# A change to a kernel

A Trainium2 kernel in Tile. Each change is traced through the code before it is run; then its result is given, and at the end why.

## The inputs

From the reference program:

~~~python
D_MODEL = 1024
BATCH = 1
SEQ = 1024
DEPTH = 1
DEC_BATCH = 1
DEC_SEQ = 64
PAST_LEN = 1024
CHUNK = 64
EPS = 1e-6
N_BRANCH = 3
POOL_WINDOWS = (2, 4, 8, 16)
POOL_GROUPS = 4
POOL_GW = D_MODEL // 8
D_A = POOL_GROUPS * POOL_GW
POOL_HIST = 16 - 1
SGU_LEN = 128
SGU_GROUPS = 4
D_B = D_MODEL // 2
SGU_GW = D_B // SGU_GROUPS
GLA_HEADS = 4
GLA_DK = D_MODEL // 2 // GLA_HEADS
GLA_DV = D_MODEL // GLA_HEADS
D_CK = GLA_HEADS * GLA_DK
D_CV = GLA_HEADS * GLA_DV
GLA_RANK = 16
GLA_NORMALIZER = 16.0
GLA_BLOCK = CHUNK // 4
SPLIT_SIZES = (D_A, D_A, D_B, D_B, D_B, D_CK, D_CK, D_CV, D_CV, GLA_RANK, N_BRANCH * D_MODEL)
D_IN = 2 * D_A + 3 * D_B + 2 * D_CK + 2 * D_CV + GLA_RANK + N_BRANCH * D_MODEL
kernel_name = "hybrid_pool_sgu_gla_streaming_step"
_drawn_inputs = setup_inputs
def setup_inputs(seed: int = 0) -> dict:
    key = jax.random.key(seed)
    ks = jax.random.split(key, 26)
    nrm = lambda k, shape, s: jax.random.normal(k, shape, jnp.float32) * s
    D = D_MODEL
    return {
        "x_prompt": nrm(ks[0], (BATCH, SEQ, D), 1.0),
        "x_sample": nrm(ks[1], (DEC_BATCH, DEC_SEQ, D), 1.0),
        "state_pool": nrm(ks[2], (DEPTH, DEC_BATCH, POOL_HIST, D_A), 1.0),
        "state_gla": nrm(ks[3], (DEPTH, DEC_BATCH, GLA_HEADS, GLA_DK, GLA_DV), 1.0),
        "c_prompt": nrm(ks[4], (BATCH, D), 1.0),
        "c_sample": nrm(ks[5], (DEC_BATCH, D), 1.0),
        "ada_w": nrm(ks[6], (DEPTH, D, 3 * D), 0.3 * D ** -0.5),
        "ada_b": nrm(ks[7], (DEPTH, 3 * D), 0.1),
        "pre_norm_g": 1.0 + nrm(ks[8], (DEPTH, D), 0.05),
        "post_norm_g": 1.0 + nrm(ks[9], (DEPTH, D), 0.05),
        "w_in": nrm(ks[10], (DEPTH, D, D_IN), D ** -0.5),
        "pool_w": nrm(ks[11], (DEPTH, POOL_GROUPS, POOL_GW, POOL_GW), POOL_GW ** -0.5),
        "pool_scale": 1.0 + nrm(ks[12], (DEPTH, D_A), 0.1),
        "sgu_norm_g": 1.0 + nrm(ks[13], (DEPTH, D_B), 0.05),
        "sgu_w": nrm(ks[14], (DEPTH, SGU_GROUPS, SGU_LEN, SGU_LEN), SGU_LEN ** -0.5),
        "sgu_b": 1.0 + nrm(ks[15], (DEPTH, SGU_GROUPS, SGU_LEN), 0.1),
        "gla_wa2": nrm(ks[16], (DEPTH, GLA_RANK, D_CK), GLA_RANK ** -0.5),
        "gla_ba": nrm(ks[17], (DEPTH, D_CK), 0.1),
        "gla_norm_g": 1.0 + nrm(ks[18], (DEPTH, GLA_DV), 0.05),
        "w_oa": nrm(ks[19], (DEPTH, D_A, D), D_A ** -0.5),
        "w_ob": nrm(ks[20], (DEPTH, D_B, D), D_B ** -0.5),
        "w_oc": nrm(ks[21], (DEPTH, D_CV, D), D_CV ** -0.5),
        "w_out": nrm(ks[22], (DEPTH, D, D), D ** -0.5),
    }
def setup_inputs(seed=0):
    import zlib
    import numpy as np
    out = dict(_drawn_inputs(seed))
    spreads = {}
    factors = {'state_pool': 5.544,
     'post_norm_g': 5.346,
     'pool_scale': 5.594,
     'sgu_b': 5.31,
     'gla_norm_g': 8.0}
    for name, (base, spread) in spreads.items():
        noise = np.random.default_rng([zlib.crc32(name.encode()), seed]).standard_normal(out[name].shape)
        drawn = base * np.exp(spread * noise) if base else spread * noise
        out[name] = __import__('jax').numpy.asarray(drawn.astype(out[name].dtype))
    for name, factor in factors.items():
        out[name] = (out[name] * factor).astype(out[name].dtype)
    return out
~~~

## The kernel

This version passes the check below. Parts that the changes do not touch are left out, as marked.

~~~python
from contextlib import ExitStack
import concourse.bass as bass
import concourse.tile as tile
from concourse import mybir
from concourse._compat import with_exitstack
F32 = mybir.dt.float32
F32R = mybir.dt.float32r
BF16 = mybir.dt.bfloat16
U8 = mybir.dt.uint8
AF = mybir.ActivationFunctionType
ALU = mybir.AluOpType
AX = mybir.AxisListType
PSUM = bass.MemoryType.PSUM
P = 128
D = 1024
KB = D // P
TH = 512
NS = 64
SH = NS // 2
PC = TH + SH
CH = PC // 2
EPS = 1e-6
HIST = 15
LEVELS = (64, 32, 16, 8, 4, 2, 1)
WINDOWS = (2, 4, 8, 16)
O_A, O_GA, O_U, O_VB, O_GB = 0, 512, 1024, 1536, 2048
O_Q, O_K, O_VC, O_GC, O_ZLR, O_GM = 2560, 3072, 3584, 4608, 5632, 5648
UC = 256
BLK = PC + 16
AHEAD = 400
LATER = 1
N3 = 43
NCF = P + 64 + P
@with_exitstack
def tile_hybrid_pool_sgu_gla_step(
    ctx: ExitStack,
    tc: tile.TileContext,
    x_prompt,
    x_sample,
# ... lines 40 to 61 left out
    cst_mask,
    y_prompt,
    y_sample,
    new_pool_prompt,
    new_gla_prompt,
    new_pool_sample,
    new_gla_sample,
    new_sgu_v_sample,
):
    nc = tc.nc
    act, dve, pool, pe, sp = nc.scalar, nc.vector, nc.gpsimd, nc.tensor, nc.sync
    adaw, win, woa, wob, woc, wout = ada_w[0], w_in[0], w_oa[0], w_ob[0], w_oc[0], w_out[0]
    cpool = ctx.enter_context(tc.tile_pool(name="cpool", bufs=1))
    mpool = ctx.enter_context(tc.tile_pool(name="mpool", bufs=1))
    bpool = ctx.enter_context(tc.tile_pool(name="bpool", bufs=1))
    dpool = ctx.enter_context(tc.tile_pool(name="dpool", bufs=1, space=bass.MemoryType.DRAM))
    first = ExitStack()
    c1pool = first.enter_context(tc.tile_pool(name="c1pool", bufs=1))
    serial = [0]
    cur = {}
    def nm(base):
        serial[0] += 1
        return f"{base}_{serial[0]}"
    def const(shape, dt, name):
        return cpool.tile(shape, dt, name=name, tag=name, bufs=1)
    def const1(shape, dt, name, bufs=1):
        return c1pool.tile(shape, dt, name=nm(name), tag=name, bufs=bufs)
    def dram(shape, name):
        return dpool.tile(shape, F32, name=name, tag=name, bufs=1)
    def blk(name="blk", dt=F32):
        return cur["blk"](name, dt)
    def stage(name, dt):
        return bpool.tile([P, BLK], dt, name=nm(name), tag="s", bufs=9)
    def extra(name, dt=F32):
        return bpool.tile([P, PC], dt, name=nm(name), tag="x", bufs=8)
    cur["blk"] = extra
    roles = {}
    def role(name, lane="", dt=F32):
        n = roles[name]
        return cur["p2"].tile([P, PC], dt, name=nm(name), tag=name + lane, bufs=n)
    def small(n, lane="a"):
        return mpool.tile([P, 8], F32, name=nm("sm"), tag="small" + lane, bufs=14)
    def scratch(lane="a"):
        return mpool.tile([P, 512], BF16, name=nm("scr"), tag="scr" + lane, bufs=1)
    def apsum(lane=""):
        return cur["aps"].tile([P, 512], F32, name=nm("aps"), tag="aps" + lane, bufs=cur["naps"])
    def spsum():
        return cur["sps"].tile([P, 2, 512], F32, name=nm("sps"), tag="sps", bufs=cur["nsps"])
    def halves(ap):
        return ap.rearrange("p (c n) -> p c n", c=2)
    cf = const([P, NCF], F32, "cf")
    one = cf[:, 0:P]
    recip = cf[:, P : P + 64].rearrange("p (g w) -> p g w", g=4)
    ident = cf[:, P + 64 :]
    rows = extra("rows")[:58, 0:P]
    cols = const([P, 58], F32, "cols")
    for dst, src in (
        (rows[38:46, :], c_prompt),
        (rows[46:54, :], c_sample),
        (rows[0:24, :], ada_b),
        (rows[24:32, :], pre_norm_g),
        (rows[32:36, :], pool_scale),
        (rows[36:38, :], gla_norm_g),
        (rows[54:58, :], sgu_norm_g),
    ):
        sp.dma_start(dst, src.rearrange("o (r c) -> (o r) c", c=P))
    sp.dma_start(cf, cst_f32)
    bar = extra("bar")[:4, 0:P]
    sp.dma_start(bar, gla_ba.rearrange("o (r c) -> (o r) c", c=P))
    nhalf = const([P, 8], F32, "nhalf")
    dve.memset(nhalf, -0.5)
    ba_col = const([P, 4], F32, "ba_col")
    pscale = const([P, 4], F32, "pscale")
    glag = const([P, 2], F32, "glag")
    th_c = const([P, 16], F32, "th_c")
    ccv = const([P, 16], F32, "ccv")
    cc = const([P, KB, 2], F32, "cc")
    cc4 = const([P, KB, 4], F32R, "cc4")
    mod_a = const([P, KB, 2], F32, "mod_a")
# ... lines 141 to 143 left out
    def columns():
        ps = apsum()
# ... lines 146 to 148 left out
        dve.tensor_copy(ba_col, ps[:, 64:68])
        dve.tensor_scalar(pscale, cols[:, 32:36], 0.5, None, op0=ALU.mult)
        dve.tensor_scalar(glag, cols[:, 36:38], 0.5 * P ** -0.5, None, op0=ALU.mult)
        act.activation(th_c, cols[:, 38:54], AF.Tanh, scale=0.5)
        dve.scalar_tensor_tensor(ccv, th_c, 1.0, cols[:, 38:54], op0=ALU.add, op1=ALU.mult)
        dve.tensor_scalar(
            cc, ccv.rearrange("p (s k) -> p k s", s=2), 0.5, None, op0=ALU.mult
        )
        dve.tensor_copy(cc4[:, :, 0:2], cc)
        dve.tensor_sub(cc4[:, :, 2:4], cc, cc4[:, :, 0:2].bitcast(F32))
    def rstd_of(dst, ss, n, scale, rowsn=P):
        dve.tensor_scalar(dst[:rowsn, :n], ss, scale, EPS, op0=ALU.mult, op1=ALU.add)
        pool.tensor_tensor(dst[:rowsn, :n], dst[:rowsn, :n], nhalf[:rowsn, :n], op=ALU.pow)
    z_q = [dram([P, 2 * PC], f"z_q{i}") for i in range(4)]
    z_k = [dram([P, 2 * PC], f"z_k{i}") for i in range(4)]
    z_bc = [dram([P, 2 * TH], f"z_bc{i}") for i in range(4)]
# ... lines 165 to 175 left out
    def put_later(dst, src):
        later.append([LATER, dst, src])
    def tick(steps=1):
        for e in later:
            e[0] -= steps
        while later and later[0][0] <= 0:
            _, dst, src = later.pop(0)
            sp.dma_start(dst, src)
    def store(dst, pc, t):
        put_later(dst[:, pc * PC : (pc + 1) * PC], t)
    def x_src(i):
        return x_sample[0] if i == 8 else x_prompt[0, i * P : (i + 1) * P, :]
    def y_dst(i):
        return y_sample[0] if i == 8 else y_prompt[0, i * P : (i + 1) * P, :]
    xs = []
    def x_load_norm():
        for i in (8, 0, 1, 2, 3, 4, 5, 6, 7):
            m = NS if i == 8 else P
            xt = [hblk("x", F32), hblk("x", F32)]
            for j in range(2):
                sp.dma_start(xt[j][:m, 0:512], x_src(i)[:, j * 512 : (j + 1) * 512])
            ss = small(2)
            for j in range(2):
# ... lines 199 to 204 left out
            for j in range(2):
                dve.tensor_scalar(
                    xt[j][:m, 0:512], xt[j][:m, 0:512], r[:m, 0:1], None, op0=ALU.mult
                )
            if i == 8:
# ... lines 210 to 212 left out
    def hblk(name, dt=F32R):
        return cur["hpool"].tile([P, PC], dt, name=nm(name), tag="h", bufs=56)
    def split(src, dst, hi_eng, lo_eng):
        hi, lo = dst
        if hi_eng is act:
            act.copy(hi, src)
        else:
            hi_eng.tensor_copy(hi, src)
        lo_eng.tensor_sub(lo, src, hi.bitcast(F32))
    Hb = {n: [None] * 4 for n in ("B11", "B21", "B22", "T1", "T2", "T3", "T4")}
    def late(name, dt=F32):
        return const1([P, 512], dt, "late", 4)
    xst = late("xst").rearrange("p (k n) -> p k n", k=KB)
    def x_sample_t(xt):
        ps = apsum()
        for k in range(KB):
            pe.transpose(
                ps[:, k * NS : (k + 1) * NS],
                xt[k // 4][:NS, (k % 4) * P : (k % 4 + 1) * P],
                ident[:NS, :NS],
            )
        act.copy(xst, ps.rearrange("p (k n) -> p k n", k=KB))
    def x_blocks(j):
        t = []
        for k in (2 * j, 2 * j + 1):
            tt = []
            for p in range(2):
# ... lines 240 to 247 left out
                if p:
                    dve.tensor_scalar(
                        q[:, 0:TH], ps, mod_a[:, k, 0:1], mod_b[:, k, 0:1],
                        op0=ALU.mult, op1=ALU.add,
                    )
                else:
                    act.activation(
                        q[:, 0:TH], ps, AF.Identity,
                        scale=mod_a[:, k, 0:1], bias=mod_b[:, k, 0:1],
                    )
                act.activation(
                    q[:, TH:PC], xst[:, k, p * SH : (p + 1) * SH], AF.Identity,
                    scale=mod_a[:, k, 1:2], bias=mod_b[:, k, 1:2],
                )
                tt.append(q)
# ... lines 263 to 267 left out
        def put(name, src, he, le):
            hl = (alloc(name)[:, 0:PC], alloc(name)[:, 0:PC])
            split(src, hl, he, le)
            dst[name][j] = hl
# ... lines 272 to 283 left out
    def ada_load(q):
        out = []
        for k in range(KB):
            w = (hblk if q else stage)("adaw", F32 if q < 4 else F32R)[:, 0:512]
            out.append(w)
            sp.dma_start(
                (w if q < 4 else w.bitcast(F32)).rearrange("p (s c) -> p s c", s=2),
                adaw[k * P : (k + 1) * P, 0 : 2 * D].rearrange("p (s c) -> p s c", s=2)[
                    :, :, q * UC : (q + 1) * UC
                ],
            )
        return out
    def ada_shift_scale(q):
        n = 2 if q < 4 else 4
        acc = apsum()[0:n, :]
        for k in range(KB):
# ... lines 300 to 302 left out
            else:
                wh = cur["wpool"].tile(
# ... lines 305 to 372 left out
    def whl(name, tag):
        return cur["wpool"].tile(
            [P, 512], F32R, name=nm(name), tag=tag, bufs=cur["nw"]
        )
    turn = [0]
    def w_split(src, nkk):
        hi = whl("hi", "whi")[:, 0 : nkk * P].rearrange("p (k c) -> p k c", c=P)
        lo = whl("lo", "wlo")[:, 0 : nkk * P].rearrange("p (k c) -> p k c", c=P)
        turn[0] += 1
        with tc.high_priority(AHEAD):
            act.copy(hi, src)
            (pool if turn[0] % 3 == 0 else dve).tensor_sub(lo, src, hi.bitcast(F32))
        return hi, lo
    def s_unit(src, c0, Bb, nkk, post, off=0, feed=None):
        v = src.rearrange("(k two p) n -> two p k n", two=2, p=P)
        raw = []
        for j in range(2):
            r = cur["wpool"].tile([P, 4, UC], F32, name=nm("raw"), tag="wraw", bufs=cur["nraw"])
# ... lines 391 to 393 left out
        def A(i, j):
            return raw[j][:, :nkk, i * P : (i + 1) * P]
        def sf(a, b, sub):
            t = cur["wpool"].tile([P, 4, P], F32, name=nm("sf"), tag="wsf", bufs=cur["nsf"])
            t = t[:, :nkk, :]
            with tc.high_priority(AHEAD):
                (pool.tensor_sub if sub else pool.tensor_add)(t, a, b)
            return t
# ... lines 402 to 417 left out
        def product(ps, w, name, first):
            w = w_split(w, nkk)
            for kk in range(nkk):
                step(ps, w, name, kk, first)
        def view(t):
            return halves(t[:, off : off + PC])
# ... lines 424 to 471 left out
    cm = const([P, 7 * 256 + 2 * P], U8, "cm")
    eye_m = cm[:, 1792 : 1792 + P]
# ... lines 474 to 487 left out
        ps = apsum()
# ... lines 489 to 501 left out
        ps = apsum()
# ... lines 503 to 588 left out
        ps = apsum()
        items = []
        las = blk("las")[:, 0 : 4 * NS]
        for head in range(4):
# ... lines 593 to 609 left out
    def win_unit(c0, post, off=0):
        return s_unit(win, c0, Hb, 4, post, off)
    def keep(dst):
        def post(i, p, t):
            store(dst[i], p, t[:, 0:PC])
        return post
# ... lines 616 to 632 left out
    def silu2(t):
        th = blk("th")[:, 0:PC]
        act.activation(th, t, AF.Tanh, scale=0.5)
        dve.scalar_tensor_tensor(t, th, 1.0, t, op0=ALU.add, op1=ALU.mult)
    def post_gc(head):
        def post(i, p, t):
            silu2(t[:, 0:PC])
            store(z_gc[2 * head + i], p, t[:, 0:PC])
        return post
    def post_gm(b0):
        def post(i, p, t):
            act.activation(t[:, 0:PC], t[:, 0:PC], AF.Tanh, scale=0.5)
            store(z_gm[b0 + i], p, t[:, 0:PC])
        return post
    st = {}
    def run_sum(e, n, w):
        cur_, step, base = e, 1, 0
        while step < w:
            nx = blk("run")
            dve.tensor_add(
                nx[:, base + step : n], cur_[:, base + step : n], cur_[:, base : n - step]
            )
            cur_, base, step = nx, base + step, step * 2
        return cur_
    def hist_out(dst, g, src):
        ps = apsum()
        pe.transpose(ps[:HIST, 0:P], src, ident)
        ho = const1([HIST, P], F32, "ho", 2)
        act.copy(ho, ps[:HIST, 0:P])
        put_later(dst[0, 0, :, g * P : (g + 1) * P], ho)
    def post_a(unit):
        def mean_minus(d, s, e, n, w):
            dve.scalar_tensor_tensor(
                d, s[:, HIST : HIST + n], 1.0 / w, e[:, HIST : HIST + n],
                op0=ALU.mult, op1=ALU.subtract,
            )
        def post(i, p, t):
            g = 2 * unit + i
            w = WINDOWS[g]
            es = st.get(("es", g))
            if es is None:
                es = st["es", g] = const1([P, HIST + NS], F32, "es", 2)
                dve.tensor_copy(es[:, 0:HIST], hist_s[:, g, :])
# ... lines 676 to 691 left out
            ps = apsum()
            pe.matmul(ps, lc["plw"][:, g, :], d[:, 0:TH], start=True, stop=True)
            yp = st["yp", g, p] = blk("yp")
            act.activation(yp[:, 0:TH], ps, AF.Copy, scale=pscale[:, g : g + 1])
            if p == 1:
                st.pop(("es", g))
# ... lines 698 to 701 left out
                ps = apsum()
                pe.matmul(ps[:, 0:NS], lc["plw"][:, g, :], d[:, 0:NS], start=True, stop=True)
                for q in range(2):
                    act.activation(
                        st["yp", g, q][:, TH:PC],
                        ps[:, q * SH : (q + 1) * SH],
                        AF.Copy,
                        scale=pscale[:, g : g + 1],
                    )
        return post
    def post_ga(unit):
        def post(i, p, t):
            g = 2 * unit + i
            silu2(t[:, 0:PC])
            yp = st.pop(("yp", g, p))
            pool.tensor_mul(t[:, 0:PC], t[:, 0:PC], yp[:, 0:PC])
            store(z_ya[g], p, t[:, 0:PC])
        return post
    def post_vb(unit):
        def post(i, p, t):
            g = 2 * unit + i
            gs = slice(g * P, (g + 1) * P)
            if not vtok:
                vtok.extend(extra("vtok")[:, 0:512] for _ in range(8))
                vtok.append(late("vtoks")[:NS, :])
            ps = apsum()
            for c in range(4):
                cs = slice(c * P, (c + 1) * P)
                pe.transpose(ps[:, cs], t[:, cs], ident)
            for c in range(4):
                cs = slice(c * P, (c + 1) * P)
                if c % 2:
                    dve.tensor_copy(vtok[4 * p + c][:, gs], ps[:, cs])
                else:
                    act.copy(vtok[4 * p + c][:, gs], ps[:, cs])
            ps = apsum()
            pe.transpose(ps[:SH, 0:P], t[:, TH:PC], ident)
            act.copy(vtok[8][p * SH : (p + 1) * SH, gs], ps[:SH, 0:P])
        return post
    vtok = []
    def layer_norm(v, m):
        s6 = small(6)
        dve.bn_stats(s6[:m, 0:6], v)
        mv = small(2)
        dve.bn_aggr(mv[:m, 0:2], s6[:m, 0:6])
        r = small(1)
        rstd_of(r, mv[:m, 1:2], 1, 1.0, m)
        dve.tensor_scalar(v, v, mv[:m, 0:1], r[:m, 0:1], op0=ALU.subtract, op1=ALU.mult)
    def sgu():
        sgub, wmT = lc["sgub"], lc["wmT"]
        ss = const1([P, 4, NS], F32, "ssv")
        layer_norm(vtok[8], NS)
        gv = late("gv")[:NS, :]
        sp.dma_start(gv, sgu_norm_g[0:1, :].broadcast_to([NS, 512]))
        pool.tensor_mul(gv, vtok[8], gv)
        put_later(new_sgu_v_sample[0, 0], gv)
        ps = apsum()
        for g in range(4):
            pe.matmul(
                ps[:, g * NS : (g + 1) * NS],
                vtok[8][:, g * P : (g + 1) * P],
                wmT[:NS, g, 0:NS],
                start=True,
                stop=True,
            )
        for g in range(4):
            dve.scalar_tensor_tensor(
# ... lines 769 to 771 left out
                sgub[:, g * P : g * P + NS],
                op0=ALU.mult,
                op1=ALU.add,
            )
        yield 3.0
        for p in range(2):
# ... lines 778 to 780 left out
            for g in range(4):
                ps = apsum()
                for c in range(4):
                    pe.matmul(
                        ps[:, c * P : (c + 1) * P],
                        vtok[4 * p + c][:, g * P : (g + 1) * P],
                        wmT[:, g, :],
                        start=True,
                        stop=True,
                    )
                t = stage("t", F32)
                dve.scalar_tensor_tensor(
                    t[:, 0:TH].rearrange("p (c i) -> p c i", c=4),
                    ps.rearrange("p (c i) -> p c i", c=4),
                    cols[:, 54 + g : 55 + g],
                    sgub[:, g * P : (g + 1) * P].unsqueeze(1).broadcast_to([P, 4, P]),
                    op0=ALU.mult,
                    op1=ALU.add,
                )
# ... lines 800 to 804 left out
    def post_u(unit):
        def post(i, p, t):
            st["u", 2 * unit + i, p] = t
        return post
    def post_gb(unit):
        def post(i, p, t):
            g = 2 * unit + i
            t = t[:, 0:PC]
            silu2(t)
            u = st.pop(("u", g, p))
            dve.scalar_tensor_tensor(t, t, 0.5, u[:, 0:PC], op0=ALU.mult, op1=ALU.mult)
            store(z_ub[g], p, t)
        return post
    def load(src, c0, n, name, alloc=None):
        t = (alloc or blk)(name, F32)
        sp.dma_start(t[:, 0:n], src[:, c0 : c0 + n])
        return t
    def level_factors(X, q, k, bc, W, s):
        def v(t):
            return t[:, :W].rearrange("p (b two s) -> p b two s", two=2, s=s)
        bv, xv, kv, qv = v(bc), v(X), v(k), v(q)
        ref = bv[:, :, 0, s - 1 : s].broadcast_to([P, W // (2 * s), s])
        dve.tensor_sub(xv[:, :, 1, :], bv[:, :, 1, :], ref)
        if s > 1:
            dve.tensor_sub(xv[:, :, 0, :], ref, bv[:, :, 0, :])
            act.activation(X[:, :W], X[:, :W], AF.Exp, scale=1.0 / 16)
            pool.tensor_mul(xv[:, :, 0, :], xv[:, :, 0, :], kv[:, :, 0, :])
        else:
            act.activation(xv[:, :, 1, :], xv[:, :, 1, :], AF.Exp, scale=1.0 / 16)
            pool.tensor_copy(xv[:, :, 0, :], kv[:, :, 0, :])
        dve.tensor_mul(xv[:, :, 1, :], xv[:, :, 1, :], qv[:, :, 1, :])
    def decayed(q, k, bc, W, L, alloc, lane):
        nch = W // L
        bv = bc[:, :W].rearrange("p (c t) -> p c t", t=L)
        E = small(nch, lane)
        act.activation(E[:, 0:nch], bv[:, :, L - 1], AF.Exp, scale=1.0 / 16)
        kd, qd = alloc("kd", F32), alloc("qd", F32)
        dve.tensor_sub(
            kd[:, :W].rearrange("p (c t) -> p c t", t=L),
            bv[:, :, L - 1 : L].broadcast_to([P, nch, L]),
            bv,
        )
        act.activation(kd[:, :W], kd[:, :W], AF.Exp, scale=1.0 / 16)
        pool.tensor_mul(kd[:, :W], kd[:, :W], k[:, :W])
        act.activation(qd[:, :W], bc[:, :W], AF.Exp, scale=1.0 / 16)
        pool.tensor_mul(qd[:, :W], qd[:, :W], q[:, :W])
        return E, kd, qd
    def snew(lane):
        return cur["p2"].tile([P, 256], F32, name=nm("S"), tag="S" + lane, bufs=4)
    attT, s_keep = [], []
    def gla_prep(head, h, lane, alloc):
        q = load(z_q[head], h * PC, TH, "q", alloc)
        k = load(z_k[head], h * PC, TH, "k", alloc)
        bc = load(z_bc[head], h * TH, TH, "bc", alloc)
        v = []
        for j in range(2):
            t = alloc("v", F32)[:, 0:512].rearrange("p (c d) -> p c d", c=2)
            sp.dma_start(t, z_v[head][h][:, 2 * j : 2 * j + 2, :])
            v += [t[:, 0, :], t[:, 1, :]]
        return (q, k, bc, v) + decayed(q, k, bc, TH, P, alloc, lane)
    def gla(head, h, n, prep=None):
        lane = "ab"[n % 2]
        q, k, bc, v, E, kd, qd = prep or gla_prep(
            head, h, lane, lambda name, dt: role(name, lane)
        )
        att = attT[n % 2]
        yield 2.0
        ps = apsum(lane)
        for c in range(4):
            pe.transpose(ps[:, c * P : (c + 1) * P], kd[:, c * P : (c + 1) * P], ident)
        ktok = role("ktok", lane)
        act.copy(ktok[:, 0:512], ps)
        for li, s in enumerate(LEVELS):
            X = role("X", lane)
            level_factors(X, q, k, bc, TH, s)
            ps = apsum(lane)
            for c in range(4):
                xc = X[:, c * P : (c + 1) * P]
                if s == 64:
                    pe.matmul(
                        ps[:64, c * P + 64 : (c + 1) * P], xc[:, 0:64], xc[:, 64:128],
                        start=True, stop=True,
                    )
                else:
                    pe.matmul(ps[:, c * P : (c + 1) * P], xc, xc, start=True, stop=True)
            if s == 64:
                dve.tensor_copy(
                    att[:64, :, 64:128], ps[:64, :].rearrange("p (c i) -> p c i", c=4)[:, :, 64:]
                )
            else:
                dve.copy_predicated(
                    att.rearrange("p c (b two s) -> p (c b) two s", two=2, s=s)[:, :, 1, :],
                    cm[:, li * 256 : (li + 1) * 256].rearrange("p (b s) -> p b s", s=s),
                    ps.rearrange("p (b two s) -> p b two s", two=2, s=s)[:, :, 1, :],
                )
            yield 2.0
        ps = apsum(lane)
        for c in range(4):
            cs = slice(c * P, (c + 1) * P)
            pe.matmul(ps[:, cs], k[:, cs], q[:, cs], start=True, stop=True)
        dve.copy_predicated(
            att,
            eye_m.unsqueeze(1).broadcast_to([P, 4, P]),
            ps.rearrange("p (c i) -> p c i", c=4),
        )
        yield 1.0
        osb = [role("osb", lane), role("osb", lane)]
        ss = small(4, lane)
        state = s_keep[head] if h == 1 else None
        for c in range(4):
            ps = apsum(lane)
            o, kv = ps[:, 0:256], ps[:, 256:512]
            cs = slice(c * P, (c + 1) * P)
            pe.matmul(kv, ktok[:, cs], v[c], start=True, stop=True)
            pe.matmul(o, att[:, c, :], v[c], start=True, stop=state is None)
            if state is not None:
                pe.matmul(o, qd[:, cs], state, start=False, stop=True)
            new = s_keep[head] if (c == 3 and h == 0) else snew(lane)
            if state is None:
                act.copy(new, kv)
            else:
                dve.scalar_tensor_tensor(
                    new, state, E[:, c : c + 1], kv, op0=ALU.mult, op1=ALU.add
                )
            state = new
            act.activation(scratch(lane)[:, 0:256], o, AF.Square, accum_out=ss[:, c : c + 1])
            dve.tensor_copy(osb[c // 2][:, (c % 2) * 256 : (c % 2 + 1) * 256], o)
            yield 1.2
        if h == 1:
            put_later(new_gla_prompt[0, 0, head], state)
        r = small(4, lane)
        rstd_of(r, ss[:, 0:4], 4, 1.0 / (256 * P))
        for c in range(4):
            o = osb[c // 2][:, (c % 2) * 256 : (c % 2 + 1) * 256]
            dve.tensor_scalar(o, o, r[:, c : c + 1], None, op0=ALU.mult)
        for b in range(2):
            g = load(z_gc[2 * head + b], h * PC, TH, "gc", lambda name, dt: role(name, lane))
            ps = apsum(lane)
            for c in range(4):
                o = osb[c // 2][:, (c % 2) * 256 + b * P : (c % 2) * 256 + (b + 1) * P]
                pe.transpose(ps[:, c * P : (c + 1) * P], o, ident)
            dve.scalar_tensor_tensor(
                g[:, 0:TH], ps, glag[:, b : b + 1], g[:, 0:TH], op0=ALU.mult, op1=ALU.mult
            )
            put_later(z_yc[2 * head + b][:, h * PC : h * PC + TH], g[:, 0:TH])
        yield 2.0
    def gla_sample(lane):
        W = 4 * NS
        q, k = role("q", lane), role("k", lane)
        for z, t in ((z_q, q), (z_k, k)):
            for head in range(4):
                sp.dma_start(
                    t[:, head * NS : (head + 1) * NS].rearrange("p (a n) -> p a n", a=2),
                    z[head].rearrange("p (a n) -> p a n", a=2)[:, :, TH:PC],
                )
        v = []
        for j in range(2):
            t = role("v", lane)[:, 0:512].rearrange("p (c d) -> p c d", c=2)
            for c in range(2):
                sp.dma_start(t[:NS, c, :], z_vs[2 * j + c])
            v += [t[:NS, 0, :], t[:NS, 1, :]]
        bc = bc_s.rearrange("p h t -> p (h t)")
        att = role("bc", lane)[:NS, 0 : 4 * NS].rearrange("p (c i) -> p c i", c=4)
        pool.memset(att, 0.0)
        E, kd, qd = decayed(q, k, bc, W, NS, lambda name, dt: role(name, lane), lane)
        ps = apsum(lane)
        for c in range(4):
            pe.transpose(ps[:NS, c * P : (c + 1) * P], kd[:, c * NS : (c + 1) * NS], ident)
        ktok = role("ktok", lane)
        act.copy(ktok[:NS, 0:512], ps[:NS, :])
        s0s = []
        for c in range(4):
            s0 = snew(lane)
            sp.dma_start(s0, state_gla[0, 0, c])
            s0s.append(s0)
            ps = apsum(lane)
            pe.matmul(
                ps[:, 0:256], ktok[:NS, c * P : (c + 1) * P], v[c], start=True, stop=True
            )
            new = snew(lane)
            dve.scalar_tensor_tensor(
                new, s0, E[:, c : c + 1], ps[:, 0:256], op0=ALU.mult, op1=ALU.add
            )
            put_later(new_gla_sample[0, 0, c], new)
        yield 4.0
        for li, s in enumerate(LEVELS):
            if s == 64:
                continue
            X = role("X", lane)
            level_factors(X, q, k, bc, W, s)
            ps = apsum(lane)
            for c in range(4):
                xc = X[:, c * NS : (c + 1) * NS]
                pe.matmul(ps[:NS, c * NS : (c + 1) * NS], xc, xc, start=True, stop=True)
            dve.copy_predicated(
                att.rearrange("p c (b two s) -> p c b two s", two=2, s=s)[:, :, :, 1, :],
                cm[:NS, li * 256 : (li + 1) * 256]
                .rearrange("p (c x) -> p c x", c=4)[:, :, 0:SH]
                .rearrange("p c (b s) -> p c b s", s=s),
                ps[:NS, 0:W].rearrange("p (c b two s) -> p c b two s", c=4, two=2, s=s)[
                    :, :, :, 1, :
                ],
            )
            yield 1.2
        ps = apsum(lane)
        for c in range(4):
            cs = slice(c * NS, (c + 1) * NS)
            pe.matmul(ps[:NS, cs], k[:, cs], q[:, cs], start=True, stop=True)
        dve.copy_predicated(
            att,
            eye_m[:NS, 0:NS].unsqueeze(1).broadcast_to([NS, 4, NS]),
            ps[:NS, 0:W].rearrange("p (c i) -> p c i", c=4),
        )
        osb = [role("osb", lane), role("osb", lane)]
        ss = small(4, lane)
        for c in range(4):
            ps = apsum(lane)
            pe.matmul(ps[:NS, 0:256], att[:, c, :], v[c], start=True, stop=False)
            pe.matmul(
                ps[:NS, 0:256], qd[:, c * NS : (c + 1) * NS], s0s[c], start=False, stop=True
            )
            act.activation(
                scratch(lane)[:NS, 0:256], ps[:NS, 0:256], AF.Square, accum_out=ss[:NS, c : c + 1]
            )
            dve.tensor_copy(osb[c // 2][:NS, (c % 2) * 256 : (c % 2 + 1) * 256], ps[:NS, 0:256])
        r = small(4, lane)
        rstd_of(r, ss[:NS, 0:4], 4, 1.0 / (256 * P), NS)
        ps = apsum(lane)
        for c in range(4):
            for b in range(2):
                j = 2 * c + b
                o = osb[c // 2][:NS, (c % 2) * 256 + b * P : (c % 2) * 256 + (b + 1) * P]
                dve.tensor_scalar(o, o, r[:NS, c : c + 1], None, op0=ALU.mult)
                pe.transpose(ps[:, j * NS : (j + 1) * NS], o, ident[:NS, :NS])
        g = role("gc", lane)[:, 0:512].rearrange("p (j n) -> p j n", j=8)
        def cols_s(z):
            return z.rearrange("p (a n) -> p a n", a=2)[:, :, TH:PC]
        for j in range(8):
            gj = g[:, j, :].rearrange("p (a n) -> p a n", a=2)
            sp.dma_start(gj, cols_s(z_gc[j]))
        for j in range(8):
            dve.scalar_tensor_tensor(
                g[:, j, :], ps[:, j * NS : (j + 1) * NS], glag[:, j % 2 : j % 2 + 1], g[:, j, :],
                op0=ALU.mult, op1=ALU.mult,
            )
        for j in range(8):
            put_later(cols_s(z_yc[j]), g[:, j, :].rearrange("p (a n) -> p a n", a=2))
        yield 4.0
    def pair_of(src, alloc=blk):
        hl = (alloc("hi", F32R)[:, 0:PC], alloc("lo", F32R)[:, 0:PC])
        turn[0] += 1
        split(src, hl, act, pool if turn[0] % 3 == 0 else dve)
        return hl
    def branch_in(z):
        y = []
        for b in range(4):
            y.append([])
            for p in range(2):
                t = load(z[b], p * PC, PC, "y", extra)
                y[b].append(pair_of(t[:, 0:PC], cur["y"]))
        return y
    def yc_in(dst, allocs):
        for j in range(4):
            t = [
                [load(z_yc[2 * j + i], p * PC, PC, "y", extra)[:, 0:PC] for p in range(2)]
                for i in range(2)
            ]
            strassen_b(dst, j, t[0], t[1], lambda name: allocs[j](name, F32R))
            yield 1.0
    def w_unit(src, c0, nk, alloc=None):
        out = []
        for k0 in range(0, nk, 4):
            r = cur["wpool"].tile([P, 4, UC], F32, name=nm("raw"), tag="wraw", bufs=cur["nraw"])
            sp.dma_start(
                r, src[k0 * P : (k0 + 4) * P, c0 : c0 + UC].rearrange("(k p) n -> p k n", p=P)
            )
            for j in range(2):
# ... lines 1082 to 1088 left out
                with tc.high_priority(AHEAD):
                    act.copy(hi, s)
                    (pool if turn[0] % 2 == 0 else dve).tensor_sub(lo, s, hi.bitcast(F32))
                out += [(hi[:, i, :], lo[:, i, :]) for i in range(2)]
        return out
    def project(br, y, src):
        nk = len(y)
        for unit in range(4):
            w = w_unit(src, unit * UC, nk)
            for b in range(2):
                for p in range(2):
                    ps = spsum()
                    for k in range(nk):
                        hi, lo = (x[:, b * P : (b + 1) * P] for x in w[k])
                        yh, yl = y[k][p]
                        for c in range(2):
                            cs = slice(c * CH, (c + 1) * CH)
                            o = ps[:, c, 0:CH]
                            pe.matmul(o, hi, yh[:, cs], start=(k == 0), stop=False)
                            pe.matmul(o, hi, yl[:, cs], start=False, stop=False)
                        for c in range(2):
                            cs = slice(c * CH, (c + 1) * CH)
                            pe.matmul(
                                ps[:, c, 0:CH], lo, yh[:, cs], start=False, stop=(k == nk - 1)
                            )
                    j = 2 * unit + b
# ... lines 1115 to 1118 left out
                    dve.scalar_tensor_tensor(
                        tv, tv, 1.0, ps[:, :, 0:CH], op0=ALU.add, op1=ALU.mult
                    )
                    if br:
# ... lines 1123 to 1126 left out
    def m_pair(k, p, t):
        mp[k, p] = hl = pair_of(t, cur["y"] if k < 4 else blk)
        for j in range(2):
            pool.tensor_copy(
                ms[j][:, k, p * SH : (p + 1) * SH], hl[j][:, TH:PC].bitcast(F32)
            )
    def post_c(u):
        def post(i, p, t):
            j, t = 2 * u + i, t[:, 0:PC]
            th = load(z_gm[16 + j], p * PC, PC, "gm", extra)[:, 0:PC]
            dve.scalar_tensor_tensor(t, th, 1.0, t, op0=ALU.add, op1=ALU.mult)
            m = load(z_m[j], p * PC, PC, "m", extra)[:, 0:PC]
            pool.tensor_add(t, t, m)
            if u < 3:
                store(z_m[j], p, t)
            else:
                m_pair(j, p, t)
        return post
    ms = []
    def out_in():
        for k in range(6):
            for p in range(2):
                m_pair(k, p, load(z_m[k], p * PC, PC, "m", extra)[:, 0:PC])
                yield 1.0
    def out_phase():
        gate = {}
        for s in range(2):
            for j in range(2):
                gate[s, j] = stage("gate", F32)
                sp.dma_start(gate[s, j][:, 0:512], z_gate[s][j])
        ob = [[blk("ob"), blk("ob")] for _ in range(9)]
        ss = [small(4) for _ in range(9)]
        def finish(i, n):
            r = small(1)
            dve.tensor_reduce(r[:n, 0:1], ss[i][:n, 0:4], axis=AX.X, op=ALU.add)
            rstd_of(r, r[:n, 0:1], 1, 0.25 / D, n)
            for j in range(2):
                xt = stage("xr", F32)
                sp.dma_start(xt[:n, 0:512], x_src(i)[:, j * 512 : (j + 1) * 512])
                o = ob[i][j][:n, 0:512]
                dve.scalar_tensor_tensor(
                    o, o, r[:n, 0:1], xt[:n, 0:512], op0=ALU.mult, op1=ALU.add
                )
                sp.dma_start(y_dst(i)[:, j * 512 : (j + 1) * 512], o)
        for u in range(4):
            w = w_unit(wout, u * UC, KB, extra)
            for i in range(9):
                n = NS if i == 8 else P
                ps = spsum()[:n, 0, 0:UC]
                for k in range(KB):
                    if i == 8:
                        mh, ml = ms[0][:, k, :], ms[1][:, k, :]
                    else:
                        cs = slice((i % 4) * P, (i % 4 + 1) * P)
                        mh, ml = (x[:, cs] for x in mp[k, i // 4])
                    wh, wl = w[k]
                    pe.matmul(ps, mh, wh, start=(k == 0), stop=False)
# ... lines 1184 to 1187 left out
                )
                cs = slice((u % 2) * UC, (u % 2 + 1) * UC)
                g = gate[(1 if i == 8 else 0, u // 2)]
                dve.tensor_mul(ob[i][u // 2][:n, cs], ps, g[:n, cs])
                if u == 3:
                    finish(i, n)
                yield 2.6
    def run(*gens):
        for g in gens:
            for _ in g:
                tick()
    def chain(*gens):
        for g in gens:
            yield from g
    def weave(main, side, ratio, finish=True):
        credit = 0.0
        for c in main:
# ... lines 1205 to 1214 left out
    def part(gen, n):
        for _ in range(n):
            try:
                yield next(gen)
            except StopIteration:
                return
    def overlap(*makers):
        live, todo, steps = [], list(makers), 0
        while live or todo:
            if todo and (not live or (len(live) == 1 and steps >= 10)):
                live.append(todo.pop(0)())
                steps = 0
            steps += 1
            for g in list(live):
                try:
                    yield next(g)
                except StopIteration:
                    live.remove(g)
    with first as ph:
        cur["sps"] = ph.enter_context(tc.tile_pool(name="sps", bufs=1, space=PSUM))
        cur["aps"] = ph.enter_context(tc.tile_pool(name="aps", bufs=1, space=PSUM))
        cur["wpool"] = ph.enter_context(tc.tile_pool(name="wpool", bufs=1))
        cur["hpool"] = ph.enter_context(tc.tile_pool(name="hpool", bufs=1))
# ... lines 1238 to 1244 left out
        def feed(j):
            if j < 3:
                ada_shift_scale(j + 1)
            x_blocks(j)
        run(
            s_unit(win, O_Q, Hb, 4, keep(z_q[0:2]), feed=feed),
            decay(),
            win_unit(O_K, keep(z_k[0:2])),
        )
        late_consts()
        run(
            win_unit(O_Q + 256, keep(z_q[2:4])),
            win_unit(O_K + 256, keep(z_k[2:4])),
        )
        for head in range(4):
            run(win_unit(O_VC + head * 256, post_v(head)))
        for u in range(2):
            run(
                win_unit(O_A + u * 256, post_a(u), off=HIST),
                win_unit(O_GA + u * 256, post_ga(u)),
            )
        for u in range(2):
            run(
                win_unit(O_U + u * 256, post_u(u)),
                win_unit(O_GB + u * 256, post_gb(u)),
            )
        for u in range(4):
            run(win_unit(O_GC + u * 256, post_gc(u)))
        run(win_unit(O_VB, post_vb(0)), win_unit(O_VB + 256, post_vb(1)))
        gm = [win_unit(O_GM + j * 256, post_gm(2 * j)) for j in range(12)]
        weave(sgu(), chain(*gm[0:3]), 3.0)
        gate_steps = ada_gate()
        for g in gm[3:10]:
            weave(g, part(gate_steps, 4), 1.0)
        run(gate_steps)
        tick(LATER)
        prep = gla_prep(0, 0, "a", extra)
        run(*gm[10:12])
        tick(LATER)
    def proj_ab():
        yield from project(0, branch_in(z_ya), woa)
        yield from project(1, branch_in(z_yb), wob)
    with ExitStack() as ph:
        cur["wpool"] = ph.enter_context(tc.tile_pool(name="wpool2", bufs=1))
        cur["nraw"], cur["nsf"], cur["nw"] = 3, 3, 3
        py = ph.enter_context(tc.tile_pool(name="py", bufs=1))
        def yblk(name, dt=F32R):
            return py.tile([P, PC], dt, name=nm(name), tag="y", bufs=17)
        cur["y"] = yblk
        projections = proj_ab()
        with ExitStack() as ph2:
            p2 = cur["p2"] = ph2.enter_context(tc.tile_pool(name="p2", bufs=1))
            cur["sps"] = ph2.enter_context(tc.tile_pool(name="sps2", bufs=1, space=PSUM))
            cur["aps"] = ph2.enter_context(tc.tile_pool(name="aps2", bufs=1, space=PSUM))
            cur["nsps"], cur["naps"] = 2, 2
            roles.update(q=1, k=1, bc=1, v=3, kd=1, qd=2, X=4, osb=2, gc=2, ktok=2)
            for i in range(2):
                a = p2.tile([P, 4, P], F32, name=nm("attT"), tag="attT", bufs=2)
                pool.memset(a, 0.0)
                attT.append(a)
            for i in range(4):
                s_keep.append(p2.tile([P, 256], F32, name=nm("sk"), tag="sk", bufs=4))
            makers = [lambda: gla(0, 0, 0, prep)]
            for n in range(1, 4):
                makers.append(lambda n=n: gla(n, 0, n))
            makers.append(lambda: gla_sample("a"))
            for n in range(5, 9):
                makers.append(lambda n=n: gla(n - 5, 1, n))
            weave(overlap(*makers), projections, 0.32, False)
            tick(LATER)
        with ExitStack() as ph3:
            p3 = ph3.enter_context(tc.tile_pool(name="p3", bufs=1))
            cur["blk"] = lambda name, dt: p3.tile([P, PC], dt, name=nm(name), tag="blk3", bufs=N3)
            cur["sps"] = ph3.enter_context(tc.tile_pool(name="sps3", bufs=1, space=PSUM))
            cur["aps"] = ph3.enter_context(tc.tile_pool(name="aps3", bufs=1, space=PSUM))
            cur["nsps"], cur["naps"] = 3, 2
            Cb = {n: [None] * 4 for n in Hb}
            weave(yc_in(Cb, (blk, blk, blk, yblk)), projections, 6.0)
            for u in range(4):
                if u == 3:
                    for j in range(2):
                        ms.append(
                            stage("ms", F32R)[:, 0:512].rearrange("p (k n) -> p k n", k=KB)
                        )
                run(s_unit(woc, u * UC, Cb, 4, post_c(u)))
            tick(LATER)
            run(out_in())
            run(out_phase())
            tick(LATER)
_INS = [
    "x_prompt", "x_sample", "state_pool", "state_gla", "c_prompt", "c_sample", "ada_w", "ada_b",
    "pre_norm_g", "post_norm_g", "w_in", "pool_w", "pool_scale", "sgu_norm_g", "sgu_w", "sgu_b",
    "gla_wa2", "gla_ba", "gla_norm_g", "w_oa", "w_ob", "w_oc", "w_out",
]
_OUTS = [
# ... lines 1340 to 1342 left out
def _constants():
    import numpy as np
    f = np.ones((P, NCF), np.float32)
    for g, w in enumerate(WINDOWS):
        for t in range(16):
            f[:, P + g * 16 + t] = np.float32(1.0) / np.float32(min(w, t + 1))
    f[:, P + 64 :] = np.eye(P, dtype=np.float32)
    u = np.zeros((P, 7 * 256 + 2 * P), np.float32)
    j = np.arange(P)[:, None]
    i = np.arange(P)[None, :]
    for li, s in enumerate(LEVELS):
        ok = (j // (2 * s) == i // (2 * s)) & (j % (2 * s) < s) & (i % (2 * s) >= s)
        right = ok[:, (np.arange(P) % (2 * s)) >= s]
        u[:, li * 256 : (li + 1) * 256] = np.tile(right, (1, 4))
# ... lines 1357 to 1359 left out
def kernel(**inputs):
    import numpy as _np
    import concourse.bacc as _bacc
    import concourse.tile as _tile
    from concourse import mybir as _mybir
    from concourse.bass_utils import run_bass_kernel_spmd as _run
# ... lines 1366 to 1370 left out
    for name, a in given:
        arrays[f"in_{name}_dram"] = a
        args.append(
            nc.dram_tensor(
                f"in_{name}_dram", a.shape, _mybir.dt.from_np(a.dtype), kind="ExternalInput"
            ).ap()
        )
    for i, shape in enumerate(_OUTS):
        args.append(
            nc.dram_tensor(f"out_{i}_dram", shape, F32, kind="ExternalOutput").ap()
        )
    with _tile.TileContext(nc, schedule_with_timeline_sim=True) as tc:
        tile_hybrid_pool_sgu_gla_step(tc, *args)
    r = _run(nc, [arrays], core_ids=[0])
    return tuple(r.results[0][f"out_{i}_dram"] for i in range(len(_OUTS)))
~~~

## The check

Each version is built for the chip and then run in the instruction-level simulator with its race detector on. The run must end, and the outputs must be finite and agree with the reference within bounds. A version can fail by a data race, a semaphore race, a deadlock, NaN or inf, wrong values, a read of memory that it has not written, or a refusal by the build. The simulator fills memory that was never written with NaN and refuses most reads of bytes that still belong to an earlier tile. Tile gives a tile its slot at its first write; tiles of one tag take their slots in the order in which the code first writes them, while other ready work may be reordered; a deadlock over slots is found when the kernel is built.

## Change 1, to the kernel above

~~~diff
--- before.py
+++ after.py
@@ -850,7 +850,7 @@
         pool.tensor_mul(qd[:, :W], qd[:, :W], q[:, :W])
         return E, kd, qd
     def snew(lane):
-        return cur["p2"].tile([P, 256], F32, name=nm("S"), tag="S" + lane, bufs=4)
+        return cur["p2"].tile([P, 256], F32, name=nm("S"), tag="S" + lane, bufs=3)
     attT, s_keep = [], []
     def gla_prep(head, h, lane, alloc):
         q = load(z_q[head], h * PC, TH, "q", alloc)
@@ -862,6 +862,13 @@
             sp.dma_start(t, z_v[head][h][:, 2 * j : 2 * j + 2, :])
             v += [t[:, 0, :], t[:, 1, :]]
         return (q, k, bc, v) + decayed(q, k, bc, TH, P, alloc, lane)
+    def qone(head, h, lane):
+        R = cur["p2"].tile([P, 4, 192], F32, name=nm("R"), tag="R" + lane, bufs=1)
+        sp.dma_start(
+            R[:, :, 0:P],
+            z_q[head][:, h * PC : h * PC + TH].rearrange("p (c i) -> p c i", c=4),
+        )
+        return R
     def gla(head, h, n, prep=None):
         lane = "ab"[n % 2]
         q, k, bc, v, E, kd, qd = prep or gla_prep(
@@ -874,23 +881,29 @@
             pe.transpose(ps[:, c * P : (c + 1) * P], kd[:, c * P : (c + 1) * P], ident)
         ktok = role("ktok", lane)
         act.copy(ktok[:, 0:512], ps)
-        for li, s in enumerate(LEVELS):
+        R = qone(head, h, lane)
+        for li, s in enumerate(LEVELS[:-1]):
             X = role("X", lane)
             level_factors(X, q, k, bc, TH, s)
             ps = apsum(lane)
             for c in range(4):
                 xc = X[:, c * P : (c + 1) * P]
-                if s == 64:
-                    pe.matmul(
-                        ps[:64, c * P + 64 : (c + 1) * P], xc[:, 0:64], xc[:, 64:128],
-                        start=True, stop=True,
-                    )
+                if s >= 32:
+                    for b in range(64 // s):
+                        l, r = 2 * s * b, 2 * s * b + s
+                        pe.matmul(
+                            ps[l : l + s, c * P : c * P + s], xc[:, l : l + s], xc[:, r : r + s],
+                            start=True, stop=True,
+                        )
                 else:
                     pe.matmul(ps[:, c * P : (c + 1) * P], xc, xc, start=True, stop=True)
-            if s == 64:
-                dve.tensor_copy(
-                    att[:64, :, 64:128], ps[:64, :].rearrange("p (c i) -> p c i", c=4)[:, :, 64:]
-                )
+            if s >= 32:
+                for b in range(64 // s):
+                    l, r = 2 * s * b, 2 * s * b + s
+                    dve.tensor_copy(
+                        att[l : l + s, :, r : r + s],
+                        ps[l : l + s, :].rearrange("p (c i) -> p c i", c=4)[:, :, 0:s],
+                    )
             else:
                 dve.copy_predicated(
                     att.rearrange("p c (b two s) -> p (c b) two s", two=2, s=s)[:, :, 1, :],
@@ -898,16 +911,26 @@
                     ps.rearrange("p (b two s) -> p b two s", two=2, s=s)[:, :, 1, :],
                 )
             yield 2.0
-        ps = apsum(lane)
-        for c in range(4):
-            cs = slice(c * P, (c + 1) * P)
-            pe.matmul(ps[:, cs], k[:, cs], q[:, cs], start=True, stop=True)
-        dve.copy_predicated(
-            att,
-            eye_m.unsqueeze(1).broadcast_to([P, 4, P]),
-            ps.rearrange("p (c i) -> p c i", c=4),
+        bv = bc[:, :TH].rearrange("p (c b two) -> p c b two", c=4, two=2)
+        odd = R[:, :, P:]
+        dve.tensor_sub(odd, bv[:, :, :, 1], bv[:, :, :, 0])
+        act.activation(odd, odd, AF.Exp, scale=1.0 / 16)
+        dve.tensor_mul(
+            odd, odd, q[:, :TH].rearrange("p (c b two) -> p c b two", c=4, two=2)[:, :, :, 1]
         )
-        yield 1.0
+        for c2 in range(2):
+            ps = apsum(lane)[:, 0:384].rearrange("p (c n) -> p c n", c=2)
+            for c in range(2):
+                cs = slice((2 * c2 + c) * P, (2 * c2 + c + 1) * P)
+                pe.matmul(ps[:, c, :], k[:, cs], R[:, 2 * c2 + c, :], start=True, stop=True)
+            av = att[:, 2 * c2 : 2 * c2 + 2, :]
+            dve.copy_predicated(av, eye_m.unsqueeze(1).broadcast_to([P, 2, P]), ps[:, :, 0:P])
+            dve.copy_predicated(
+                av.rearrange("p c (b two) -> p c b two", two=2)[:, :, :, 1],
+                cm[:, 6 * 256 : 6 * 256 + P].rearrange("p (c b) -> p c b", c=2),
+                ps[:, :, P:],
+            )
+        yield 2.0
         osb = [role("osb", lane), role("osb", lane)]
         ss = small(4, lane)
         state = s_keep[head] if h == 1 else None
@@ -928,7 +951,7 @@
                 )
             state = new
             act.activation(scratch(lane)[:, 0:256], o, AF.Square, accum_out=ss[:, c : c + 1])
-            dve.tensor_copy(osb[c // 2][:, (c % 2) * 256 : (c % 2 + 1) * 256], o)
+            act.copy(osb[c // 2][:, (c % 2) * 256 : (c % 2 + 1) * 256], o)
             yield 1.2
         if h == 1:
             put_later(new_gla_prompt[0, 0, head], state)
@@ -936,7 +959,7 @@
         rstd_of(r, ss[:, 0:4], 4, 1.0 / (256 * P))
         for c in range(4):
             o = osb[c // 2][:, (c % 2) * 256 : (c % 2 + 1) * 256]
-            dve.tensor_scalar(o, o, r[:, c : c + 1], None, op0=ALU.mult)
+            act.activation(o, o, AF.Copy, scale=r[:, c : c + 1])
         for b in range(2):
             g = load(z_gc[2 * head + b], h * PC, TH, "gc", lambda name, dt: role(name, lane))
             ps = apsum(lane)
@@ -1297,7 +1320,7 @@
             cur["sps"] = ph2.enter_context(tc.tile_pool(name="sps2", bufs=1, space=PSUM))
             cur["aps"] = ph2.enter_context(tc.tile_pool(name="aps2", bufs=1, space=PSUM))
             cur["nsps"], cur["naps"] = 2, 2
-            roles.update(q=1, k=1, bc=1, v=3, kd=1, qd=2, X=4, osb=2, gc=2, ktok=2)
+            roles.update(q=1, k=1, bc=1, v=3, kd=1, qd=2, X=3, osb=2, gc=2, ktok=2)
             for i in range(2):
                 a = p2.tile([P, 4, P], F32, name=nm("attT"), tag="attT", bufs=2)
                 pool.memset(a, 0.0)
~~~

### Trace

1. The hunks, in order.
   - `snew`: tag `"S"+lane` goes from 4 to 3 slots of 1,024 B. Its users are `gla` and `gla_sample`.
   - `qone`: new tag `"R"+lane`, one slot, [P,4,192] F32, with columns 0:128 filled by DMA from `z_q`.
   - `gla` levels: `LEVELS[:-1]`. For s = 64 and 32, small matmuls per block and plain copies into `att`.
   - Diagonal and s = 1: merged into two 384-column products per call of `gla`, each followed by two `copy_predicated`.
   - `osb` copy and its scaling move from `dve` to `act`.
   - `roles` X goes from 4 to 3 slots.

2. Space per partition. R adds 2 lanes × 3,072 = 6,144 B. S gives back 2 × 1,024 = 2,048 B, and X gives back 2 × 544 × 4 = 4,352 B. The net is −256 B, so space raises no problem.

3. Block matmuls. At s = 64, b = 0 gives l = 0, r = 64: output `ps[0:64, c*128 : c*128+64]`, contraction over 128 partitions. At s = 32, b = 0 gives l = 0, r = 32, and b = 1 gives l = 64, r = 96. Outputs start on partitions 0 and 64, in separate quadrants of one bank, and each matmul has `start=True`. In one quadrant the four c products use disjoint columns and none accumulates later, so cleared bits lose nothing. The copies read `ps[l:l+s]`, columns 0:s of each c, exactly what was written. They write `att[l:l+s, :, r:r+s]`, start partitions 0 and 64. The s = 32 mask is j in the left half, i in the right half of the same 64-block, which is those two squares. Values agree.

4. Does the merged s = 1 level give the same numbers? Before, X right was exp((bc_odd − bc_even)/16)·q_odd and X left was k_even. Now `odd` is that right factor, 64 columns per c, and `k[:, cs]` supplies every row. The mask `cm[:, 6*256 : 6*256+P]` holds two of the four tiled 64-column copies, matching c = 2. It keeps only even j with i = j + 1. Width is 2 × 192 = 384 fp32, inside one bank. All 192 columns of R are written first: 0:128 by `qone`, 128:192 by `tensor_sub`. The sources are `z_q` and the loaded `bc` and `q`. This is sound.

5. Engine moves. `act.copy` from PSUM to SBUF and `AF.Copy` with a [P,1] scale are legal; the kernel already uses the latter with `pscale`. Tile orders Square, copy and scaling through the tiles. X with 3 slots: each X is freed once its level's matmuls finish, and no later level needs two old ones.

6. `snew` in `gla`: `state` and `new` are two tiles alive at once, and the last one also waits for its store. `s_keep` has its own tag. Three slots carry the chain `new` ← `state`, since each old state is released after its `qd` matmul and its update. With h = 0, c = 0..2 take the slots and c = 3 goes to `s_keep`.

7. `snew` in `gla_sample("a")`. The tag list says this function is partly left out, but its printed body has no marker. First writes of `Sa` in code order: s0_0, new_0, s0_1, new_1, s0_2, new_2, s0_3, new_3. Each `new_c` is freed by its `put_later` store, which needs only `new_c`. Each `s0_c` is kept in `s0s` and last read by `pe.matmul(ps[:NS, 0:256], qd[...], s0s[c], ...)`, after all levels and the diagonal.

8. By hand with 3 slots. s0_0, new_0, s0_1 fill them. new_0 is stored and freed; new_1 takes its slot, is stored and freed; s0_2 takes that slot. Now s0_0, s0_1, s0_2 hold all three. new_2 needs a slot, and none of the three frees before the closing matmuls.

9. Can those closing matmuls run meanwhile? They need `att` complete, and their own `apsum("a")`. Tag `apsa` has `cur["naps"]` = 2 banks. The tile for c = 2 is written by `pe.matmul(ps[:, 0:256], ktok..., v[c])` and is read by the `new_2` instruction, which is blocked: bank one is held. The tile for c = 3 comes next in `apsa` order. It is written from `ktok` and `v[3]` and read by `new_3`, which stands behind new_2 and s0_3 in `Sa` order: bank two is held. The s = 32 level of the sample needs a third `apsa` tile, and tiles of one tag are first written in code order, so it cannot pass.

10. The cycle: new_2 waits for s0_0 to be released; that waits for the output matmul of c = 0; that waits for the level and diagonal tiles of `apsa`; those wait for the banks of c = 2 and c = 3; those wait for new_2 and new_3. Could lane b or `sps` help? They use tags `apsb`, `Sb` and `sps`, so they release nothing here.

11. Does the same count condemn the passing version? With 4 slots: s0_0, s0_1, s0_2 are held, new_2 takes the fourth, is stored and freed, then s0_3 takes it. Only new_3 waits, so only one bank (c = 3) is held. The other bank carries the levels, the diagonal and the output of c = 0, which frees s0_0. So 4 is the minimum that closes, and 3 falls one short.

12. Weighing. The new score arithmetic, R and the moved copies hold up. The shrunken `S` tag leaves a circular wait over `Sa` and `apsa` in `gla_sample` on every schedule that respects tag order, and it is met at build time, before any value is computed. The forecast is a deadlock found by the build.

Verdict before the run: it deadlocks (chance of passing: 4 in 100).

### Result

The version deadlocked.

~~~text
DeadlockException: Deadlock detected!
Tile bc_1823_11315 (needed by I-11316, InstDMACopy from kernel.py::820) is waiting for a slot of tag 'bca' of pool 'p2' (bufs=1); all of that tag's slots are held by bc_1719_10808.
Tile q_1821_11311 (needed by I-11312, InstDMACopy from kernel.py::820) is waiting for a slot of tag 'qa' of pool 'p2' (bufs=1); all of that tag's slots are held by q_1715_10792.
Tile X_1752_10953 (needed by I-10954, InstTensorTensor from kernel.py::827) is waiting for a slot of tag 'Xa' of pool 'p2' (bufs=3); all of that tag's slots are held by X_1739_10863, X_1748_10928, X_1750_10941.
Tile k_1822_11313 (needed by I-11314, InstDMACopy from kernel.py::820) is waiting for a slot of tag 'ka' of pool 'p2' (bufs=1); all of that tag's slots are held by k_1716_10793.
Tile R_1975_11968 (needed by I-11969, InstDMACopy from kernel.py::867) is waiting for a slot of tag 'Ra' of pool 'p2' (bufs=1); all of that tag's slots are held by R_1834_11346.
Tile v_1825_11319 (needed by I-11320, InstDMACopy from kernel.py::862) is waiting for a slot of tag 'va' of pool 'p2' (bufs=3); all of that tag's slots are held by v_1717_10802, v_1718_10805, v_1824_11317.
Tile gc_1922_11709 (needed by I-11710, InstDMACopy from kernel.py::820) is waiting for a slot of tag 'gca' of pool 'p2' (bufs=2); all of that tag's slots are held by gc_1772_11041, gc_1920_11701.
Tile aps_1740_10869 (needed by I-10870, InstMatmult from kernel.py::1021) is waiting for a slot of tag 'apsa' of pool 'aps2' (bufs=2); all of that tag's slots are held by aps_1732_10840, aps_1735_10846.
Tile S_1733_10842 (needed by I-10843, InstTensorScalarPtr from kernel.py::1008) is waiting for a slot of tag 'Sa' of pool 'p2' (bufs=3); all of that tag's slots are held by S_1725_10826, S_1728_10832, S_1731_10838.
[cut]
~~~

## Trying a fix

Steps 7 to 10 found it: S_1733 is new_2, Sa's 3 slots held by S_1725, S_1728, S_1731 (s0_0 to s0_2); aps_1740 is the s = 32 tile, both apsa banks held. The message is cut. A repair must keep initial states out of Sa; idle gca slots need no space.

~~~diff
--- before.py
+++ after.py
@@ -998,5 +998,7 @@
         s0s = []
         for c in range(4):
-            s0 = snew(lane)
+            if c % 2 == 0:
+                pair = role("gc", lane)
+            s0 = pair[:, (c % 2) * 256 : (c % 2 + 1) * 256]
             sp.dma_start(s0, state_gla[0, 0, c])
             s0s.append(s0)
~~~

Two gca tiles hold the four initial states, so Sa carries only new_0 to new_3, each freed by its store, and the apsa banks drain. The later g waits for the first pair, whose closing matmuls never need g, so no new cycle arises. No tag grows, and the total stays 256 B below the passing version. The main risk is a second fault in the reworked scores that the deadlock hid. Chance of passing: 87 in 100.

The patched version passed the check.

The run confirms that the patch cures the fault with `bufs=3`, X at 3 slots and R all kept; it was not run on a chip. "A repair must keep initial states out of Sa" goes too far: the passing kernel kept them there with 4 slots, and a fourth slot would open the ring too. Whether its 2,048 B over both lanes still fit beside R was not run. The load into the sample's `g` now waits for the closing matmuls of the first pair, an overlap given up. No other place needs mending.

## Why change 1 failed

The rule is the stated check's: a slot is granted at a tile's first write, and tiles of one tag are first written in code order. Four slots of `"S" + lane` protected `gla_sample` before the change: only the last `new` of `gla_sample` then waited, which left one `apsa` bank for the levels, the diagonal and the first closing product.

On a chip. The build stops while the instructions are being ordered, so no program exists and nothing reaches a chip.

The trace in hindsight. The forecast was right. Steps 7 to 10 decided it: the slot walk, the two banks left holding, and the closed ring. The message confirms the two slot waits; the links between them come from the code. One remark is unsupported: step 7 cites a tag list that calls `gla_sample` partly left out, and nothing printed says so. The forecast does not rest on it. Recounted: 6,144 − 2,048 − 4,352 = −256 B, and 2 × 192 = 384 columns. Step 11's count for four slots also holds, and rests on the printed body of `gla_sample`, which has no gap marker. What steps 3 to 5 conclude on the block matmuls, R and the moved copies is supported by the patched version, which passes with them, in the simulator only.

To carry over. When a change lowers `bufs` of a tag, check every function that draws from it, not only the edited one: count the tiles kept for a late read plus one for the short-lived ones, and if that exceeds `bufs`, follow which other tiles the blocked instruction leaves unread, here the two PSUM tiles, and whether the late reads need their slots.
